# A change to a kernel

A Trainium2 kernel in raw Bass. Each change is traced through the code before it is run; then its result is given, and at the end why.

## The inputs

From the reference program:

~~~python
D_MODEL = 1024
BATCH = 1
SEQ = 256
DEPTH = 2
PLE_DIM = 256
HEAD_DIM = 64
DIFF_HEADS = 4
DSA_HEADS = 8
IDX_HEADS = 8
IDX_DIM = 64
TOPK_MAX = 256
N_GROUPS = 4
EXPERTS_PER_GROUP = 8
TOP_K_IN_GROUP = 2
D_EXPERT = 256
ROPE_THETA = 500000.0
ROT_DIM = HEAD_DIM // 4
Q_BLOCK = 128
LN_EPS = 1e-5
NEG_INF = -1e30
ALPHA = (2 * DEPTH) ** 0.25
BETA = (8 * DEPTH) ** -0.25
DIFF_WIDTH = DIFF_HEADS * 2 * HEAD_DIM
DSA_WIDTH = DSA_HEADS * HEAD_DIM
SPLIT_SIZES = (DIFF_WIDTH, DIFF_WIDTH, DIFF_WIDTH, DSA_WIDTH, DSA_WIDTH, DSA_WIDTH,
               IDX_HEADS * IDX_DIM, IDX_DIM, IDX_HEADS, D_MODEL, D_MODEL)
W_IN_COLS = sum(SPLIT_SIZES)
MLA_HEADS = 8
MLA_Q_RANK = 256
MLA_KV_RANK = 128
MLA_NOPE = 64
MLA_ROPE = 32
MLA_V = 64
MOBA_HEADS = 8
MOBA_HEAD_DIM = 64
MOBA_BLOCK = 256
MOBA_TOPK = 3
MOBA_Q_CHUNK = 32
RET_HEADS = 4
RET_QK_DIM = 64
RET_V_DIM = 128
RET_CHUNK = 128
RET_THETA = 10000.0
PARTIAL_ROPE_DIV = 4
ATTN_Q_BLOCK = 128
D_FF = 4 * D_MODEL
NORM_EPS = 1e-6
def setup_inputs(seed=0):
    out = dict(first_inputs(seed))
    for name, value in second_inputs(seed + 1).items():
        if name != "x":
            out[name + "_2"] = value
    return out
def setup_inputs(seed=0):
    import zlib
    import numpy as np
    out = dict(_drawn_inputs(seed))
    spreads = {}
    factors = {'diff_subln_g': 6.784,
     'b_route_group': 3.896,
     'b_route_expert': 4.376,
     'attn_norm_2': 2.962,
     'mla_q_norm_2': 8.0,
     'mla_kv_norm_2': 8.0,
     'ret_gn_w_2': 6.491,
     'ret_gn_b_2': 6.42,
     'final_norm_2': 7.451,
     'mlp_norm_2': 5.239}
    for name, (base, spread) in spreads.items():
        noise = np.random.default_rng([zlib.crc32(name.encode()), seed]).standard_normal(out[name].shape)
        drawn = base * np.exp(spread * noise) if base else spread * noise
        out[name] = __import__('jax').numpy.asarray(drawn.astype(out[name].dtype))
    for name, factor in factors.items():
        out[name] = (out[name] * factor).astype(out[name].dtype)
    return out
~~~

## The kernel

This version passes the check below. Parts that the changes do not touch are left out, as marked.

~~~python
import math
from contextlib import ExitStack
import numpy as np
import concourse.bass as bass
from concourse import mybir
F32 = mybir.dt.float32
F32R = mybir.dt.float32r
I32 = mybir.dt.int32
U32 = mybir.dt.uint32
ALU = mybir.AluOpType
ACT = mybir.ActivationFunctionType
AX = mybir.AxisListType
P = 128
S = 256
T = S // P
D = 1024
KD = D // P
DEPTH = 2
NG, EPG, NE, DE = 4, 8, 32, 256
NR = NG + NE
TOPK = 64
ALPHA = (2 * DEPTH) ** 0.25
LN_EPS = 1e-5
NORM_EPS = 1e-6
GN_EPS = 1e-5
NEG = -1e30
GONE = -3e38
MAGIC = 12582912.0
INDEX_STEPS = 8 + 1 + 2 * (TOPK // 8) + 2
ROUTE_STEPS, ROUTE_ACT = 29, (3, 14)
DFF = 4096
# ... lines 32 to 35 left out
BLK = 2048
RING = 3
PAIRS = 3
CAP = 64
SLOTS = 2 * S
WORDS = DEPTH * (D * (W1["gb"] + D) + 2 * 512 * D + D * D + D * (NG + NE) + 256 * D + D * D + NE * 3 * D * DE
                 + D * (W2["g2"] + D) + 256 * 768 + P * 1024 + 3 * 512 * D + D * D + 2 * D * DFF)
def offsets(table):
    at, out = 0, {}
    for name, n in table:
        out[name] = (at, n)
        at += n
    return out, at
COLS = [(n, l, m) for l in range(DEPTH) for n, m in
# ... lines 50 to 52 left out
COL_AT, COL_N = offsets([((n, l), m) for n, l, m in COLS])
ROWS = [(n, l) for l in range(DEPTH) for n in ("ln1_g", "ln1_b", "ln2_g", "ln2_b", "small")] + [("final_norm_2", None)]
SMALL = ["b_route_group", "b_route_expert", "diff_lambda"]
C_TABLE = [("ident", 128), ("caus", 128), ("invf", 8), ("iota8", 8), ("nhalf", 8)]
# ... lines 57 to 60 left out
C_AT, C_N = offsets(C_TABLE)
# ... lines 62 to 64 left out
CX_AT = {n: (C_N + a, m) for at in (C1_AT, C2_AT) for n, (a, m) in at.items()} | C_AT
def width(spec):
    return sum(kt * (c1 - c0) for _, _, _, kt, c0, c1 in spec)
def pos_of(i):
    return ((i % 2) + 2 * (i // 4)) * 2 + (i // 2) % 2
class Step:
    def __init__(self, kind, **fields):
        self.kind = kind
        self.l = self.i = self.u = self.name = self.c = self.t = self.src = None
        for name, value in fields.items():
            object.__setattr__(self, name, value)
class Plan:
    def __init__(self, order):
        self.order = order
        self.steps, self.specs = [], []
        self.owner = []
        self.turns = 0
        self.fetched, self.split_no, self.split_block = [], {}, []
        self.buffers = [(f"ring{i}", None) for i in range(RING)]
        self.lent = {f"ring{i}" for i in range(RING)}
        self.spare, self.pace, self.lead, self.todo = [], 1, 0, []
        self.owners = {}
    def add(self, kind, **fields):
        s = Step(kind, **fields)
        self.steps.append(s)
        return s
    def bank(self, owner):
        self.owner.append(owner)
        return len(self.owner) - 1
    def either(self):
        self.turns += 1
        return "act" if self.turns % 2 else "dve"
    def use(self, what, owner):
        self.owners.setdefault(what, []).append(owner)
        return len(self.owners[what]) - 1
    def now(self, what):
        return len(self.owners[what]) - 1
    def spread_out(self, n):
        for _ in range(min(n, len(self.spare))):
            kind, fields = self.spare.pop(0)
            self.add(kind, **fields)
    def no_more_than(self, n):
        self.spread_out(max(len(self.spare) - n, 0))
    def fill(self, n=1):
        for _ in range(min(n, len(self.todo))):
            self.todo.pop(0)()
    @staticmethod
    def is_raw(spec):
        return spec[0][0] == "w_exp_down"
    def lend(self, name, lender):
        self.lent.add(name)
        self.buffers.insert(0, (name, lender))
    def recall(self, *names):
        self.lent.difference_update(names)
        self.buffers = [b for b in self.buffers if b[0] in self.lent]
    def give_back(self, i):
        name = self.fetched[i]
        if name in self.lent:
            self.buffers.append((name, i))
    def take(self, *spec):
        spec = list(spec)
        self.spread_out(self.lead)
        i = len(self.specs)
        self.specs.append(spec)
        order = self.order
        raw = self.is_raw(spec)
        ahead = [] if order is None else [j for j in range(i + 1, min(i + 4, len(order))) if not self.is_raw(order[j])][:2 + raw]
        for j in [i] + ahead:
            while len(self.fetched) <= j:
                n = len(self.fetched)
                name, before = self.buffers.pop(0)
                self.fetched.append(name)
                self.add("fetch", i=n, spec=spec if order is None else order[n], buffer=name, before=before)
            at = spec if order is None else order[j]
            if not self.is_raw(at) and j not in self.split_no:
                m = self.split_no[j] = len(self.split_block)
                self.split_block.append(j)
                self.add("split", i=j, m=m, n=width(at), buffer=self.fetched[j])
                self.give_back(j)
        self.spread_out(self.pace)
        return i
    def release(self, i):
        if self.is_raw(self.specs[i]):
            self.give_back(i)
    def tok(self, name, l, c, spec, n, owner="act", **fields):
        i = self.take(spec)
        s = self.add("tok", name=name, l=l, c=c, i=i, n=n, u=self.bank(owner), spec=spec, **fields)
        self.release(i)
        return s
    def wide(self, w, name, l, c, c0, n, src, owner="act", row=None, **fields):
        u = []
        def block(h):
            i = self.take((w, (l if row is None else row,), 4 * h, 4, c0, c0 + n))
            if h == 0:
                u.extend(self.bank(owner) for _ in range(T))
            self.add("wide", name=name, l=l, c=c, h=h, n=n, i=i, u=u, src=src, **fields)
            self.release(i)
        return [lambda: block(0), lambda: block(1)]
    def columns(self, w, name, l, c0, n, src):
        for c in range(n // 512):
            for f in self.wide(w, name, l, c, c0 + 512 * c, 512, src):
                f()
    def turn(self, name, l, n, width_, **fields):
        for g in range(0, n, 4):
            owner = self.either()
            self.add("turn", name=name, l=l, g=g // 4, first=g, n=min(4, n - g), w=width_, owner=owner, u=self.bank(owner), **fields)
    def turn_split(self, name, l, n, at=0, **fields):
        for j in range(2 * at, 2 * at + n, 2):
            owner = "act" if name in ("ln1", "ln2", "o2") and j // 2 % 2 == 0 else "dve"
            self.add("turn_split", name=name, l=l, j=j // 2, n=min(2, 2 * at + n - j), u=self.bank(owner), **fields)
    def gates(self, w, l, g, c0, src):
        use = self.use("GT", "dve")
        def block(j):
            i = self.take((w, (l,), 0, KD, c0 + 256 * j, c0 + 256 * (j + 1)))
            self.add("gate", l=l, g=g, c=j, i=i, u=self.bank("act"), src=src, use=use)
            self.release(i)
        return [lambda j=j: block(j) for j in range(4)]
    def branch(self, w, l, src, g, fa):
        gt, xt = self.now("GT"), self.now("XT")
        def block(h):
            i = self.take((w, (l,), 0, 4, 512 * h, 512 * (h + 1)))
            self.add("branch", l=l, src=src, g=g, c=h, i=i, u=[self.bank("dve"), self.bank("dve")], fa=fa, gt=gt, xt=xt)
            self.release(i)
        return [lambda h=h: block(h) for h in range(2)]
# ... lines 189 to 206 left out
    def turn_p(self, att, l, t, heads, p):
        nk = t + 1
        pt = self.use("PT", "pe")
        groups = 1 if att == "ret" or (att == "diff" and t == 0) else 2
        per = heads // groups * nk
        for g in range(groups):
            for first in range(0, per, 4):
                owner = self.either()
                self.add("turn_p", name=att, l=l, t=t, g=g, first=g * per + first, n=min(4, per - first), owner=owner,
                         ends=g == groups - 1 and first + 4 >= per, u=self.bank(owner), p=p, pt=pt)
    def first_layer(self, l):
# ... lines 218 to 251 left out
        def diff_out():
            fa = self.use("FA", "pe")
            self.turn_split("oa", l, 4, o=self.now("O"), fa=fa)
            self.todo.extend(self.branch("w_branch_diff", l, "oa", "ga", fa))
            self.todo.extend(self.gates("w_in", l, "gb", W1["gb"], src))
# ... lines 257 to 271 left out
        gt = self.use("GT", "pe")
        for c in range(4):
            self.add("ple", l=l, c=c, i=i, u=self.bank("act"), gt=gt, fa=fa)
        self.release(i)
        u = len(self.owner) - 4
        xt = self.use("XT", "pe")
        for c in range(2):
            self.add("ple_out", l=l, c=c, u=u + c, gt=gt)
        for j in range(4):
            self.turn_split("ln1", l, 2, at=j, xt=xt)
            if j < 2:
                self.add("ple_out", l=l, c=2 + j, u=u + 2 + j, gt=gt)
        i = self.take(*((name, (l,), k, 1, 0, n) for k in range(KD) for name, n in (("w_route_group", NG), ("w_route_expert", NE))))
        self.add("router", l=l, i=i, u=self.bank("dve"))
        self.release(i)
        self.spare.extend(("route", dict(l=l, t=t, n=n)) for n in range(ROUTE_STEPS) for t in range(T))
        self.pace = 0
        blocks = [f for c in range(2) for f in self.wide("w_ple_gate", "ple_gate", l, c, 512 * c, 512, ("ln1", l))]
# ... lines 290 to 342 left out
    def down(self, l, e):
        i = self.take(("w_exp_down", (l, e // EPG, e % EPG), 0, 2, 0, D))
        self.add("down", l=l, e=e, i=i, u=self.bank("act"), pt=self.now("PT"), gt=self.now("GT"))
        self.release(i)
# ... lines 347 to 377 left out
        def ret_gate(j):
            i = self.take((w, (l,), 0, KD, W2["rg"] + 256 * j, W2["rg"] + 256 * (j + 1)))
            self.add("ret_gate", l=l, c=j, i=i, u=self.bank("dve"), src=src)
            self.release(i)
# ... lines 382 to 387 left out
        def mla_out():
            fa = self.use("FA", "pe")
            self.turn_split("o0", l, 4, o=self.now("O"), fa=fa)
            self.todo.extend(self.branch("w_branch_mla_2", l, "o0", "g0", fa))
            self.todo.extend(self.gates(w, l, "g1", W2["g1"], src))
# ... lines 393 to 420 left out
        xt = self.use("XT", "pe")
# ... lines 422 to 458 left out
    def __init__(self, sem, key, table, by=1):
        self.sem, self.key, self.table, self.by, self.n = sem, key, table, by, 0
        self.known = ("walked",) in table
    def inc(self, *names):
        self.n += self.by
        for name in names:
            self.table[self.key, name] = self.n
        return self.sem, self.by
    def at(self, name):
        if name[-1] == -1:
            return 0
        return self.table[self.key, name] if self.known else self.table.get((self.key, name), 1)
class Waiter:
    def __init__(self, eng):
        self.eng, self.passed = eng, {}
    def wait_ge(self, signal, *name):
        self.reach(signal, signal.at(name) if name else signal.n)
    def reach(self, signal, value):
        if self.passed.get(signal.key, 0) < value:
            self.eng.wait_ge(signal.sem, value)
            self.passed[signal.key] = value
def build(nc, plan, table, wts, rows, cols, consts, pos, x0, x0T, pT, out):
    ctx = ExitStack()
    with ctx:
        def sb(name, *shape, dt=F32):
            return ctx.enter_context(nc.sbuf_tensor(name, [P, *shape], dt))
        def signal(name, by=1):
            return Signal(ctx.enter_context(nc.semaphore(name)), name, table, by)
        pe_done, act_done, dve_done, pool_done = (signal(f"{n}_done") for n in ("pe", "act", "dve", "pool"))
        done = {"pe": pe_done, "act": act_done, "dve": dve_done, "pool": pool_done}
        hi_done, lo_done = signal("hi_done"), signal("lo_done")
        landed = {n: signal(f"landed_{n}", 16) for n in (*(f"ring{i}" for i in range(RING)), "PT", "H", "GT", "V0")}
        xt_in = [signal(f"xt{h}_in", 16) for h in range(2)]
        cst_in, pos_in, cst1_in, rows_in, cols_in, x_in, cst2_in, cst3_in = (
            signal(f"{n}_in", 16) for n in ("cst", "pos", "cst1", "rows", "cols", "x", "cst2", "cst3"))
        p_in = [signal(f"p{l}_in", 16) for l in range(DEPTH)]
        out_done = [signal(f"out{t}", 16) for t in range(T)]
        X = sb("X", T, D)
        XT = [sb(f"XT{i}", KD, S, dt=F32R) for i in "hl"]
        FA = sb("FA", 4096, dt=F32R)
        WS = [[sb(f"WS{i}{j}", BLK, dt=F32R) for i in "hl"] for j in range(PAIRS)]
        A = sb("A", 36 * 256)
        STA = A[:, 0:2048]
        STB = A[:, 2048:5120]
        QKT = A[:, 5120:9216]
        V = sb("V", 4096)
        SC = sb("SC", 8, S)
        PT = sb("PT", 8, 2, P)
        O = sb("O", T, 512)
        GT = sb("GT", KD, S)
        H = sb("H", T, D)
        TMP = sb("TMP", 1024)
        TMP2 = sb("TMP2", 1536)
        ring = [sb(f"ring{i}", BLK) for i in range(RING)]
        OHT = sb("OHT", 1024, dt=F32R)
        PR = sb("PR", 256)
        PC = sb("PC", COL_N)
        CST = sb("CST", C_N + max(C1_N, C2_N))
        sm = sb("sm", 512)
        comb = A[:, 3 * BLK:3 * BLK + T * NE].rearrange("p (t e) -> p t e", t=T)
        OH = sb("OH", 2, T, NE)
        MK = sb("MK", T, NE)
        PS = sb("PS", T, NE)
        OFF = sb("OFF", NE)
# ... lines 523 to 530 left out
        VT = V[:, 0:3072].rearrange("p (t c) -> p t c", t=T)
        SRG = V[:, 3072:4096].rearrange("p (k s) -> p k s", k=4)
        SCF = SC[:, :, :].rearrange("p h s -> p (h s)")
        PTF = PT[:, :, :, :].rearrange("p h k q -> p (h k q)")
        HF = H[:, :, :].rearrange("p t d -> p (t d)")
        GTF = GT[:, :, :].rearrange("p k s -> p (k s)")
        MG = HF.rearrange("p (k s) -> p k s", k=KD)
        PW = GTF.rearrange("p (t d) -> p t d", t=T)
        MGS = [FA[:, i * 2048:(i + 1) * 2048].rearrange("p (k s) -> p k s", k=KD) for i in range(2)]
        OTS = [FA[:, i * 1024:(i + 1) * 1024].rearrange("p (k s) -> p k s", k=4) for i in range(2)]
        CTS = [FA[:, 2048 + i * 768:2048 + (i + 1) * 768].rearrange("p (k s) -> p k s", k=3) for i in range(2)]
        PTS = [FA[:, i * 512:(i + 1) * 512].rearrange("p (k s) -> p k s", k=2) for i in range(2)]
        UT = MGS
        buffers = {"PT": PTF, "H": HF, "GT": GTF, "V0": V[:, 0:BLK]} | {f"ring{i}": ring[i][:, :] for i in range(RING)}
        scp = ctx.enter_context(nc.psum_tensor("scp", [P, 8, S], F32))
        bank = [ctx.enter_context(nc.psum_tensor(f"bank{i}", [P, 512], F32)) for i in range(4)]
        yv = scp[:, :, :].rearrange("p a s -> p (a s)").rearrange("p (t n) -> p t n", t=T)
        MIX_STATS = sm[:, 464:512].rearrange("p (t c) -> p t c", t=T)
        def const(name):
            a, n = CX_AT[name]
            return CST[:, a:a + n]
        def col(name, l, c):
            a, n = COL_AT[name, l]
            return PC[:, a + c:a + c + 1]
        def cs(n):
            return [const(f"{f}{n}").rearrange("p (t d) -> p t d", t=T) for f in "cs"]
        def half(v, i):
            return v[64 * (i % 2):64 * (i % 2) + 64, i // 2, :]
        def tm(u, n):
            return bank[u % 4][:, 0:T * n].rearrange("p (t n) -> p t n", t=T)
        def fm(u):
            return bank[u % 4][:, :].rearrange("p (m s) -> p m s", m=2)
        def cut(pair, *ix):
            return [p_[(slice(None), *ix)] for p_ in pair]
        def views(buf, spec):
            a, out_ = 0, []
            for _, _, _, kt, c0, c1 in spec:
                n = kt * (c1 - c0)
                out_.append(buf[:, a:a + n].rearrange("p (k n) -> p k n", k=kt))
                a += n
            return out_
        def halves(i):
            return [views(w, plan.specs[i])[0] for w in WS[plan.split_no[i] % PAIRS]]
        def freed(what, use):
            return done[plan.owners[what][use]]
        def emptied(u):
            return done[plan.owner[u]]
        ident = const("ident")
        IST = STB[:, 0:T * 640].rearrange("p (t c) -> p t c", t=T)
        IW = sm[:, 104:104 + 16].rearrange("p (t h) -> p t h", t=T)
        SST = STA.rearrange("p (t c) -> p t c", t=T)
        DST = STB[:, 0:2048].rearrange("p (t c) -> p t c", t=T)
        MST = SST
        CS = QKT[:, 0:T * 416].rearrange("p (t c) -> p t c", t=T)
        QS = STB[:, 0:1536].rearrange("p (t c) -> p t c", t=T)
        KS = STB[:, 1536:3072].rearrange("p (t c) -> p t c", t=T)
        KS4 = KS.rearrange("p t (h d) -> p t h d", h=8)
        RST = STB[:, 0:1024].rearrange("p (t c) -> p t c", t=T)
        IT = QKT[:, 0:5 * S].rearrange("p (k s) -> p k s", k=5)
        ST = QKT[:, 0:8 * S].rearrange("p (k s) -> p k s", k=8)
        DT = QKT[:, 8 * S:16 * S].rearrange("p (k s) -> p k s", k=8)
        QT = QKT[0:96, 0:8 * S].rearrange("p (k s) -> p k s", k=8)
        KT = QKT[0:96, 8 * S:16 * S].rearrange("p (k s) -> p k s", k=8)
        MT = QKT[:, 0:8 * S].rearrange("p (k s) -> p k s", k=8)
        RT = QKT[:, 8 * S:12 * S].rearrange("p (k s) -> p k s", k=4)
        XR = A[:, 5120:7168].rearrange("p (k s) -> p k s", k=KD)
        RC, RS = ropeb[:, 0], ropeb[:, 1]
        XG = A[:, 0:KD * (SLOTS + CAP)].rearrange("p (k s) -> p k s", k=KD)
        YC = A[:, KD * (SLOTS + CAP):2 * KD * (SLOTS + CAP)].rearrange("p (k s) -> p k s", k=KD)
        YS = [[v.rearrange("p (j d) -> p j d", j=4) for v in pair]
              for pair in ([x_[:, :, :].rearrange("p k s -> p (k s)") for x_ in XT], (FA[:, 0:2048], FA[:, 2048:4096]))]
        G = OHT[:, :].rearrange("p (t s) -> p t s", t=T)
        CT = OHT[:, :].rearrange("p (j q) -> p j q", j=4)
        XS = [FA[:, i * 2048:(i + 1) * 2048].rearrange("p (t d) -> p t d", t=T) for i in range(2)]
        XE = [FA[:, i * 1024:(i + 1) * 1024].rearrange("p (k s) -> p k s", k=KD) for i in range(2)]
        SE = [SCF[:, 1024 + i * 512:1536 + i * 512] for i in range(2)]
        HT = [TMP[:, i * P:(i + 1) * P].rearrange("p (f s) -> p f s", f=2) for i in range(2)]
        WSL = rt[:, 24:28]
        RL = [PTF[:, 0:8 * P].rearrange("p (h s) -> p h s", h=8), SC]
        OB = [O[:, t, :].rearrange("p (h d) -> p h d", h=4) for t in range(T)]
# ... lines 611 to 620 left out
        ROUTE = [{n: sm[:, b0 + a:b0 + a + m] for n, a, m in (
# ... lines 622 to 626 left out
        STAGED = {"iq": IST[:, :, 0:512], "sq": SST, "dq": DST[:, :, 0:512], "dk": DST[:, :, 512:1024],
                  "dv": VT[:, :, 512:1024], "sv": VT[:, :, 0:512], "cq": CS, "mq": MST[:, :, 0:512], "mk": MST[:, :, 512:1024],
                  "mv": VT[:, :, 512:1024], "rv": VT[:, :, 1024:1536], "rq": RST}
        TURNED = {"IT": (IST, IT), "ST": (SST, ST), "DT": (DST, DT), "QT": (QS, QT), "KT": (KS, KT), "MT": (MST, MT), "RT": (RST, RT)}
        HEADS = {"idx": (8, lambda i: half(IT, i), lambda i: IT[64 * (i % 2):64 * (i % 2) + 64, 4, :]),
# ... lines 632 to 636 left out
        PROBS = {"diff": (4, P, lambda i: SC[:, pos_of(2 * i), :], lambda i, k: VT[:, k, 512 + i * P:512 + (i + 1) * P]),
# ... lines 638 to 641 left out
        SCALE = {"diff": 0.125, "dsa": 0.125, "mla": 96 ** -0.5, "moba": 0.125}
        SPLIT = {"oa": (OTS, lambda t, c: O[:, t, c * P:(c + 1) * P]), "ob": (OTS, lambda t, c: O[:, t, c * P:(c + 1) * P]),
# ... lines 644 to 647 left out
        SCALED = {"oa": lambda l, c: col("diff_subln_g", l, 0), "attn": lambda l, c: col("attn_norm_2", l, c),
                  "mlp": lambda l, c: col("mlp_norm_2", l, c),
                  "ct": lambda l, c: col("mla_q_norm_2", l, c) if c < 2 else col("mla_kv_norm_2", l, 0)}
        SHIFTED = {"ln1": (lambda l, c: col("ln1_g", l, c), lambda l, c: col("ln1_b", l, c)),
                   "ln2": (lambda l, c: col("ln2_g", l, c), lambda l, c: col("ln2_b", l, c)),
                   "o2": (lambda l, c: col("ret_gn_w_2", l, c), lambda l, c: col("ret_gn_b_2", l, c))}
        NORMED = {"ln1": (X, H, LN_EPS, False, 64, 2), "ln2": (X, H, LN_EPS, False, 64, 2),
# ... lines 655 to 658 left out
        ROPE = {"iq": (IST.rearrange("p t (h d) -> p t h d", d=64), 10, 0, 8),
# ... lines 660 to 665 left out
        ROPE_CS = {"iq": (RC, RS), "sq": (RC, RS), "dq": (RC, RS), "kr": cs(32), "qs": cs(32), "mq": cs(16), "rq": cs(64)}
        CTF = OHT[:, :]
        IOTA = TMP2[:, 512:1024]
        def turn_dst(s):
            f = CTF if s.name == "CT" else TURNED[s.name][1].rearrange("p k s -> p (k s)")
            return f[:, s.first * P:(s.first + s.n) * P]
        def fa_free_or_xt(eng, s):
            what, use = ("XT", s.xt) if SPLIT[s.name][0] is XT else ("FA", s.fa)
            eng.wait_ge(freed(what, use - 1), what, use - 1)
        READY = {"IT": ("rope", "iq"), "ST": ("rope", "sq"), "DT": ("rope", "dq"), "QT": ("rope", "qs"), "KT": ("k_pe",),
                 "MT": ("rope", "mq"), "RT": ("scale_r",)}
        ROPED = {"iq": ("ik", 0), "sq": ("sq", 3), "dq": ("dk", 1), "kr": ("cq", 1), "qs": ("q_up", 2), "mq": ("mk", 1), "rq": ("rq", 1)}
        SCORED = {"idx": ["IT"], "diff": ["DT"], "dsa": ["ST"], "mla": ["QT", "KT"], "moba": ["MT"], "ret": ["RT"]}
        OUT_OF = {"oa": "diff", "ob": "dsa", "o0": "mla", "o1": "moba", "o2": "ret"}
        VALUES = {"diff": ("dv", 1), "dsa": ("sv", 1), "mla": ("kv_up", 3), "moba": ("mv", 1), "ret": ("rv", 1)}
        over = [{n: signal(f"over{l}_{n}") for n in ("pe", "dve", "act")} for l in range(DEPTH)]
        over_in = [[signal(f"over{l}_in{i}", 16) for i in range(3)] for l in range(DEPTH)]
        XA = V[:, KD * S:2 * KD * S].rearrange("p (k s) -> p k s", k=KD)
        TG = V[:, 0:T * D].rearrange("p (t d) -> p t d", t=T)
        OW = [A[:, i * BLK:(i + 1) * BLK] for i in range(3)]
        SG = [SCF[:, i * 512:(i + 1) * 512].rearrange("p (m s) -> p m s", m=2) for i in range(2)]
        HG = [SCF[:, 1024 + i * 512:1024 + (i + 1) * 512].rearrange("p (m s) -> p m s", m=2) for i in range(2)]
        CB = [O[:, i, 0:S] for i in range(2)]
        OVER_BANK = [("dve", "dve", "act")[n % 3] for n in range(3 * NE)]
# ... lines 690 to 706 left out
                def free(n):
                    if n >= 4:
                        pe.wait_ge(over[l][OVER_BANK[n - 4]], "bank", n - 4)
# ... lines 710 to 740 left out
        def overflow_scalar(e, l):
            yes = e.value_load(flag[0:1, 0:1], min_val=0, max_val=1)
            with e.If(yes > 0):
                act, o_act = Waiter(e), over[l]["act"]
                for x in range(NE):
                    act.wait_ge(over[l]["pe"], "bank", 3 * x)
                    if x >= 2:
                        act.wait_ge(over[l]["pe"], "down", x - 2)
                    nc.scalar.activation(SG[x % 2], fm(3 * x), ACT.Tanh, scale=0.5).then_inc(*o_act.inc(("SG", x)))
                    act.wait_ge(over[l]["pe"], "bank", 3 * x + 2)
                    nc.scalar.copy(CB[x % 2], bank[(3 * x + 2) % 4][:, 0:S]).then_inc(*o_act.inc(("bank", 3 * x + 2), ("CB", x)))
                act.wait_ge(over[l]["dve"], "end", l)
# ... lines 753 to 764 left out
                    nc.vector.scalar_tensor_tensor(sg, sg, 1.0, g, ALU.add, ALU.mult).then_inc(*o_dve.inc(("bank", 3 * x)))
                    dve.wait_ge(over[l]["pe"], "bank", 3 * x + 1)
                    dve.wait_ge(o_dve)
                    nc.vector.scalar_tensor_tensor(sg, sg, 0.5, u_, ALU.mult, ALU.mult).then_inc(*o_dve.inc(("bank", 3 * x + 1)))
# ... lines 769 to 808 left out
            def mm(dst, lhsT, rhs, start, stop):
                return nc.tensor.matmul(dst, lhsT, rhs, start=start, stop=stop)
            def mm3(dst, l_, r_, start, stop):
                mm(dst, l_[0], r_[0], start, False)
                mm(dst, l_[0], r_[1], False, False)
                return mm(dst, l_[1], r_[0], False, stop)
            def spread(dst, name, l, c0, n):
                m = 4 * len(ROWS)
                for c in range(c0, c0 + n, 256):
                    r, w = 4 * ROWS.index((name, l)) + c // 256, min(256, c0 + n - c)
                    last = mm(dst[:, c - c0:c - c0 + w], ident[0:m, r:r + 1].broadcast_to([m, P]), PR[0:m, 0:w], True, True)
                return last
            def bank_free(u):
                if u >= 4:
                    pe.wait_ge(emptied(u - 4), "bank", u - 4)
            def scp_free(use):
                if use:
                    pe.wait_ge(freed("scp", use - 1), "scp", use - 1)
            def turned(name, l):
                for u in plan.turned[name, l]:
                    pe.wait_ge(emptied(u), "bank", u)
# ... lines 830 to 1103 left out
        def blocks_free(m):
            return plan.split_block[m - PAIRS] if m >= PAIRS else -1
        @block.vector
        def vector_program(e):
# ... lines 1108 to 1134 left out
            def add_y(what, l, t, n, *names):
                x_ = X[:, t, n * 512:(n + 1) * 512]
                nc.vector.tensor_tensor(x_, x_, yv[:, t, n * 512:(n + 1) * 512], ALU.add).then_inc(*dve_done.inc(*names))
                dve.wait_ge(dve_done)
                nc.vector.bn_stats(MIX_STATS[:, t, n * 6:n * 6 + 6], x_).then_inc(*dve_done.inc(("added", what, l, n, t)))
# ... lines 1140 to 1144 left out
            for s in plan.steps:
# ... lines 1146 to 1242 left out
                    nc.vector.tensor_copy(prm, bank[u % 4][:, 0:292]).then_inc(*dve_done.inc(("bank", u)))
# ... lines 1244 to 1277 left out
                elif s.kind == "soft":
# ... lines 1279 to 1283 left out
                    for g in range(2):
# ... lines 1285 to 1292 left out
                        dve.wait_ge(dve_done)
                        nc.vector.tensor_scalar(nb[t][:, h], mx[:, h], -scale, None, ALU.mult).then_inc(
                            *dve_done.inc(("nb", s.name, l, t, g)))
                    if s.name == "diff":
# ... lines 1297 to 1326 left out
                    nc.vector.tensor_copy(dst, bank[u % 4][0:w, 0:s.n * P]).then_inc(*dve_done.inc(("bank", u)))
# ... lines 1328 to 1337 left out
                        nc.vector.tensor_copy(ob, bank[u % 4][:, :].rearrange("p (h d) -> p h d", h=4)).then_inc(*dve_done.inc(("bank", u)))
# ... lines 1339 to 1353 left out
                        dve.wait_ge(dve_done)
                        for h in range(8):
                            p_ = pos_of(h)
                            nc.vector.tensor_scalar(O[:, t, h * 64:(h + 1) * 64], bank[u % 4][:, h * 64:(h + 1) * 64],
                                                    rzs[t][:, p_:p_ + 1], None, ALU.mult).then_inc(
                                                        *dve_done.inc(("weighted", s.name, l, t), ("bank", u)))
                elif s.kind == "turn_split":
                    hi, lo = (v[:, 2 * s.j:2 * s.j + s.n, :] for v in SPLIT[s.name][0])
                    names = [(s.name, l, s.j)] + ([("x", l + 1, s.j)] if s.name == "ln2" else [])
                    if s.name in SHIFTED:
                        scale, bias = SHIFTED[s.name]
                        Y = (TMP, TMP2)[s.j % 2][:, 0:s.n * S]
                        if s.j % 2:
                            dve.wait_ge(pe_done, "bank", u)
                            dve.reach(dve_done, tmp_used)
                            if s.name == "ln1":
                                dve.wait_ge(lo_done, "p", l)
                            for k in range(s.n):
                                c = 2 * s.j + k
                                nc.vector.tensor_scalar(Y[:, k * S:(k + 1) * S], bank[u % 4][:, k * S:(k + 1) * S], scale(l, c), bias(l, c),
                                                        ALU.mult, ALU.add).then_inc(*dve_done.inc(("bank", u), ("y", s.name, l, s.j)))
                        if s.name == "o2":
                            for k in range(s.n):
                                if s.j % 2 == 0:
                                    dve.wait_ge(act_done, "y", s.name, l, s.j)
                                else:
                                    dve.wait_ge(dve_done, "y", s.name, l, s.j)
                                dve.wait_ge(dve_done, "ret_gate", l, 1)
                                y = Y[:, k * S:(k + 1) * S]
                                nc.vector.scalar_tensor_tensor(y, y, 0.5, SRG[:, 2 * s.j + k, :], ALU.mult, ALU.mult).then_inc(
                                    *dve_done.inc(("gated", l, s.j)))
                        dve.wait_ge(act_done, s.name, l, s.j)
                        nc.vector.tensor_tensor(lo, Y.rearrange("p (c s) -> p c s", c=s.n), hi.bitcast(F32), ALU.subtract).then_inc(
                            *dve_done.inc(*names))
                        tmp_used = dve_done.n
                    elif s.name in SCALED:
                        dve.wait_ge(act_done, s.name, l, s.j)
                        dve.wait_ge(cols_in, "all")
                        for k in range(s.n):
                            nc.vector.scalar_tensor_tensor(lo[:, k, :], bank[u % 4][:, k * S:(k + 1) * S], SCALED[s.name](l, 2 * s.j + k),
                                                           hi[:, k, :].bitcast(F32), ALU.mult, ALU.subtract).then_inc(
                                                               *dve_done.inc(("bank", u), *names))
                    else:
# ... lines 1397 to 1412 left out
                elif s.kind == "merged":
                    for j in range(4):
                        hi, lo = (v[:, 2 * j:2 * j + 2, :] for v in MGS)
                        dve.wait_ge(act_done, "merged", s.stage, l, j)
                        nc.vector.tensor_tensor(lo, MG[:, 2 * j:2 * j + 2, :], hi.bitcast(F32), ALU.subtract).then_inc(
                            *dve_done.inc(("merged", s.stage, l, j)))
                elif s.kind == "load_p":
# ... lines 1420 to 1461 left out
                elif s.kind == "route":
# ... lines 1463 to 1486 left out
                    elif n in (7, 20, 21):
                        at, dst = {7: (0, r_["oh"]), 20: (0, r_["h1"]), 21: (1, r_["h2"])}[n]
                        nc.vector.tensor_scalar(dst, const("iota8"), r_["fi"][:, at:at + 1], None, ALU.is_equal).then_inc(*dve_done.inc(name))
                    elif n == 8:
                        nc.vector.reciprocal(r_["gz"], r_["gz"]).then_inc(*dve_done.inc(name))
# ... lines 1492 to 1535 left out
                    nc.vector.tensor_copy(OFF[:, :], b[:, 96:128]).then_inc(*dve_done.inc(("bank", u)))
# ... lines 1537 to 1578 left out
                    nc.vector.scalar_tensor_tensor(h, h, 0.5, v[:, 1], ALU.mult, ALU.mult).then_inc(*dve_done.inc(("bank", u), ("HT", l, s.e)))
                elif s.kind == "slot_weights":
                    dve.wait_ge(pe_done, "bank", u)
                    nc.vector.tensor_copy(WSL, bank[u % 4][:, 0:4]).then_inc(*dve_done.inc(("bank", u), ("slot_weights", l)))
# ... lines 1583 to 1627 left out
                elif s.kind == "mlp_up":
                    hi, lo = (v[:, 2 * s.c:2 * s.c + 2, :] for v in UT)
                    dve.wait_ge(pool_done, "squared", l, s.q, s.c)
                    dve.wait_ge(act_done, "mlp_up", l, s.q, s.c)
                    nc.vector.tensor_tensor(lo, rq[s.c % 2], hi.bitcast(F32), ALU.subtract).then_inc(*dve_done.inc(("mlp_up", l, s.q, s.c)))
                    tmp_used = dve_done.n
                elif s.kind == "mlp_down" and s.q == 3 and s.c == 3:
# ... lines 1635 to 1645 left out
        def scalar_program(e):
            act = Waiter(e)
            first = {}
            def fa_free(fa):
                act.wait_ge(freed("FA", fa - 1), "FA", fa - 1)
            e.dma_start(XR[:, 0:4, :], x0T[:, 0:4, :]).then_inc(*xt_in[0].inc(("all",)))
            e.dma_start(CST[:, 0:C_N], consts[0:P * C_N].rearrange("(p n) -> p n", p=P)).then_inc(*cst_in.inc(("all",)))
            e.dma_start(posi[:, :], pos).then_inc(*pos_in.inc(("all",)))
            for h in range(2):
                act.wait_ge(xt_in[h], "all")
                nc.scalar.copy(XT[0][:, 4 * h:4 * h + 4, :], XR[:, 4 * h:4 * h + 4, :]).then_inc(*act_done.inc(("x0", h)))
            for s in plan.steps:
                l, i, u, t = s.l, s.i, s.u, s.t
                if s.kind == "split":
                    hi = WS[s.m % PAIRS][0]
                    for k in range(2):
                        c = slice(k * (s.n // 2), s.n // 2 if k == 0 else s.n)
                        act.wait_ge(landed[s.buffer], "block", i)
                        if blocks_free(s.m) >= 0:
                            act.wait_ge(pe_done, "read", blocks_free(s.m))
                        nc.scalar.copy(hi[:, c], buffers[s.buffer][:, c]).then_inc(*hi_done.inc(("half", i, k)))
                elif s.kind == "wide" and s.name == "ple_gate" and s.h:
                    for t in range(T):
                        act.wait_ge(pe_done, "bank", u[t])
                        nc.scalar.activation(TG[:, t, s.c * 512:(s.c + 1) * 512], bank[u[t] % 4][:, :], ACT.Tanh, scale=0.5).then_inc(
                            *act_done.inc(("bank", u[t]), ("ple_gate", l, 2 * s.c + 1)))
                elif s.kind == "tok":
# ... lines 1673 to 1689 left out
                elif s.kind == "relu":
# ... lines 1691 to 1693 left out
                    act.wait_ge(freed(what, s.rl - 1), what, s.rl - 1)
                    nc.scalar.activation(RL[t][:, :, 0:kl], scp[:, :, 0:kl], ACT.Relu, scale=0.125).then_inc(
                        *act_done.inc(("relu", l, t), ("scp", s.scp)))
                elif s.kind == "soft":
# ... lines 1698 to 1711 left out
                        act.wait_ge(dve_done, "k_pe", l)
                    nc.scalar.copy(turn_dst(s), bank[u % 4][0:w, 0:s.n * P]).then_inc(*act_done.inc(("bank", u)))
                elif s.kind == "turn_p" and s.owner == "act":
                    act.wait_ge(pe_done, "bank", u)
                    act.wait_ge(freed("PT", s.pt - 1), "PT", s.pt - 1)
                    nc.scalar.copy(PTF[:, s.first * P:(s.first + s.n) * P], bank[u % 4][:, 0:s.n * P]).then_inc(*act_done.inc(("bank", u)))
                elif s.kind == "turn_split":
                    hi = SPLIT[s.name][0][0][:, 2 * s.j:2 * s.j + s.n, :]
                    name = (s.name, l, s.j)
                    if s.name in SHIFTED:
                        scale, bias = SHIFTED[s.name]
                        Y = (TMP, TMP2)[s.j % 2][:, 0:s.n * S]
                        if s.j % 2 == 0:
                            act.wait_ge(pe_done, "bank", u)
                            act.wait_ge(cols_in, "all")
                            if s.j:
                                act.wait_ge(dve_done, s.name, l, s.j - 2)
                            for k in range(s.n):
                                c = 2 * s.j + k
                                nc.scalar.activation(Y[:, k * S:(k + 1) * S], bank[u % 4][:, k * S:(k + 1) * S], ACT.Identity,
                                                     scale=scale(l, c), bias=bias(l, c)).then_inc(*act_done.inc(("bank", u), ("y", *name)))
                        if s.name == "o2":
                            act.wait_ge(dve_done, "gated", l, s.j)
                        elif s.j % 2:
                            act.wait_ge(dve_done, "y", *name)
                        else:
                            act.wait_ge(act_done, "y", *name)
                        fa_free_or_xt(act, s)
                        nc.scalar.copy(hi, Y.rearrange("p (c s) -> p c s", c=s.n)).then_inc(*act_done.inc(name))
                    elif s.name in SCALED:
                        act.wait_ge(pe_done, "bank", u)
                        act.wait_ge(cols_in, "all")
                        fa_free_or_xt(act, s)
                        for k in range(s.n):
                            nc.scalar.activation(hi[:, k, :], bank[u % 4][:, k * S:(k + 1) * S], ACT.Copy,
                                                 scale=SCALED[s.name](l, 2 * s.j + k)).then_inc(*act_done.inc(name))
                    else:
                        act.wait_ge(pe_done, "bank", u)
                        fa_free_or_xt(act, s)
                        nc.scalar.copy(hi, bank[u % 4][:, 0:s.n * S].rearrange("p (c s) -> p c s", c=s.n)).then_inc(*act_done.inc(name))
                elif s.kind == "gate":
                    act.wait_ge(pe_done, "bank", u)
                    act.wait_ge(freed("GT", s.use - 1), "GT", s.use - 1)
                    nc.scalar.activation(GT[:, 2 * s.c:2 * s.c + 2, :], fm(u), ACT.Tanh, scale=0.5).then_inc(
                        *act_done.inc(("bank", u), ("gate", s.g, l, s.c)))
                elif s.kind == "merged":
# ... lines 1758 to 1762 left out
                elif s.kind == "load_p":
                    act.wait_ge(p_in[l], "all")
                    fa_free(s.fa)
                    nc.scalar.copy(PTS[0], TMP2[:, 0:512].rearrange("p (k s) -> p k s", k=2)).then_inc(*act_done.inc(("p", l)))
                elif s.kind == "normed":
# ... lines 1768 to 1770 left out
                    for c in range(s.n // step):
                        d, x = (v[:, 1, c * step:(c + 1) * step] for v in (dst, src))
                        if rms:
                            act.wait_ge(pool_done, "pow", s.name, l, 1)
                            nc.scalar.activation(d, x, ACT.Copy, scale=var).then_inc(*act_done.inc(("normed", s.name, l, c)))
                        else:
                            act.wait_ge(dve_done, "shift", s.name, l)
                            nc.scalar.activation(d, x, ACT.Identity, scale=var, bias=shift).then_inc(*act_done.inc(("normed", s.name, l, c)))
                elif s.kind == "ple_out":
                    act.wait_ge(pe_done, "bank", u)
                    act.wait_ge(freed("GT", s.gt - 1), "GT", s.gt - 1)
                    nc.scalar.copy(PW[:, :, s.c * 256:(s.c + 1) * 256], tm(u, 256)).then_inc(*act_done.inc(("bank", u), ("ple", l, s.c)))
                elif s.kind == "route" and s.n in ROUTE_ACT:
                    r_, name = ROUTE[t], ("route", l, t, s.n)
                    act.wait_ge(dve_done, "route", l, t, s.n - 1)
                    if s.n == ROUTE_ACT[0]:
                        nc.scalar.activation(r_["gp"][:, 0:NG], lg[:, t, 0:NG], ACT.Exp, bias=r_["gmx"], accum_out=r_["gz"]).then_inc(
                            *act_done.inc(name))
                    else:
                        nc.scalar.activation(r_["e8"], r_["e8"], ACT.Exp, bias=r_["emx"], accum_out=r_["es"]).then_inc(*act_done.inc(name))
                elif s.kind == "gather":
                    act.wait_ge(pe_done, "bank", u)
                    nc.scalar.activation(XG[:, s.c, 0:SLOTS], bank[u % 4][:, :], ACT.Identity, scale=col("ln1_g", l, s.c),
                                         bias=col("ln1_b", l, s.c)).then_inc(*act_done.inc(("bank", u)))
                elif s.kind == "tokens_of":
                    act.wait_ge(dve_done, "offsets", l)
# ... lines 1797 to 1804 left out
                elif s.kind == "turn_h":
                    act.wait_ge(pe_done, "bank", u)
                    nc.scalar.activation(HT[s.e % 2], bank[u % 4][:, 0:2 * CAP].rearrange("p (f s) -> p f s", f=2), ACT.Tanh, scale=0.5).then_inc(
                        *act_done.inc(("silu", l, s.e)))
                elif s.kind == "expert" and s.c:
                    act.wait_ge(pe_done, "bank", u)
                    nc.scalar.copy(SE[s.e % 2], bank[u % 4][:, :]).then_inc(*act_done.inc(("bank", u), ("SE", l, s.e)))
                elif s.kind == "x_hi":
                    fa_free(s.fa)
                    act.wait_ge(dve_done, "normed", "ln1", l, 1)
                    for t in range(T):
                        nc.scalar.copy(XS[0][:, t, :], H[:, t, :]).then_inc(*act_done.inc(("xs", l, t)))
                elif s.kind == "turn_ys":
                    act.wait_ge(pe_done, "bank", u)
                    act.wait_ge(dve_done, "slot_weights", l)
                    act.wait_ge(pool_done, "kept", l)
                    nc.scalar.activation(YS[s.n][0][:, s.j, :], bank[u % 4][:, :], ACT.Copy, scale=WSL[:, s.j:s.j + 1]).then_inc(
                        *act_done.inc(("YS", l, s.n, s.j)))
                elif s.kind == "down":
# ... lines 1824 to 1843 left out
                elif s.kind == "ret_gate":
                    act.wait_ge(pe_done, "bank", u)
                    nc.scalar.activation(SRG[:, 2 * s.c:2 * s.c + 2, :], fm(u), ACT.Tanh, scale=0.5).then_inc(*act_done.inc(("ret_gate", l, s.c)))
                elif s.kind == "mlp_up":
                    r_, n = ru[s.c % 2], 4 * s.q + s.c - 2
# ... lines 1849 to 1855 left out
                elif s.kind == "final":
                    act.wait_ge(dve_done, "out", 1)
                    e.dma_start(out[1], H[:, 1, :]).then_inc(*out_done[1].inc(("all",)))
                    act.wait_ge(out_done[1], "all")
        @block.gpsimd
        def gpsimd_program(e):
            pool = Waiter(e)
            def power(groups, base, name):
                var = sm[:, base:base + 2 * groups].rearrange("p (g c) -> p g c", c=2)[:, :, 1]
                pool.wait_ge(cst_in, "all")
                pool.wait_ge(dve_done, "var", *name)
                nc.gpsimd.tensor_tensor(var, var, const("nhalf")[:, 0:groups], ALU.pow).then_inc(*pool_done.inc(("pow", *name)))
# ... lines 1868 to 1920 left out
    at = np.arange(S, dtype=np.float64)[:, None]
    ret = np.concatenate([gamma ** at, gamma ** -at * 0.125], 1)
    c["ret"] = ret.reshape(T, P, 8).transpose(1, 0, 2).reshape(P, -1)
    def inv(dim, theta):
        return (np.float32(1.0) / (np.float32(theta) ** (np.arange(0, dim, 2, dtype=np.float32) / np.float32(dim)))).astype(np.float32)
# ... lines 1926 to 1939 left out
def kernel(**inputs):
# ... lines 1941 to 1957 left out
    def program(table):
        nc = _bacc.Bacc("TRN2", target_bir_lowering=False, num_devices=1, dynamic_dma_scratch_size=1024)
        args = {n: nc.dram_tensor(n, v.shape, _mybir.dt.from_np(v.dtype), kind="ExternalInput").ap() for n, v in arrays.items()}
        out = nc.dram_tensor("out", (T, P, D), _mybir.dt.float32, kind="ExternalOutput").ap()
        build(nc, plan, table, out=out, **args)
        return nc
# ... lines 1964 to 1968 left out
    at = 0
# ... lines 1970 to 1981 left out
~~~

## The check

Each version is built for the chip and then run in the instruction-level simulator with its race detector on. The run must end, and the outputs must be finite and agree with the reference within bounds. A version can fail by a data race, a semaphore race, a deadlock, NaN or inf, wrong values, a read of memory that it has not written, or a refusal by the build. The simulator fills memory that was never written with NaN and refuses most reads of bytes that still belong to an earlier tile.

## Change 1, to the kernel above

~~~diff
--- before.py
+++ after.py
@@ -170,7 +170,7 @@
             self.add("turn", name=name, l=l, g=g // 4, first=g, n=min(4, n - g), w=width_, owner=owner, u=self.bank(owner), **fields)
     def turn_split(self, name, l, n, at=0, **fields):
         for j in range(2 * at, 2 * at + n, 2):
-            owner = "act" if name in ("ln1", "ln2", "o2") and j // 2 % 2 == 0 else "dve"
+            owner = "act" if name == "o2" and j // 2 % 2 == 0 else "dve"
             self.add("turn_split", name=name, l=l, j=j // 2, n=min(2, 2 * at + n - j), u=self.bank(owner), **fields)
     def gates(self, w, l, g, c0, src):
         use = self.use("GT", "dve")
@@ -1363,7 +1363,8 @@
                     if s.name in SHIFTED:
                         scale, bias = SHIFTED[s.name]
                         Y = (TMP, TMP2)[s.j % 2][:, 0:s.n * S]
-                        if s.j % 2:
+                        if s.j % 2 or s.name != "o2":
+                            dve.wait_ge(cols_in, "all")
                             dve.wait_ge(pe_done, "bank", u)
                             dve.reach(dve_done, tmp_used)
                             if s.name == "ln1":
@@ -1383,6 +1384,8 @@
                                 nc.vector.scalar_tensor_tensor(y, y, 0.5, SRG[:, 2 * s.j + k, :], ALU.mult, ALU.mult).then_inc(
                                     *dve_done.inc(("gated", l, s.j)))
                         dve.wait_ge(act_done, s.name, l, s.j)
+                        if s.name != "o2":
+                            names.append(("bank", u))
                         nc.vector.tensor_tensor(lo, Y.rearrange("p (c s) -> p c s", c=s.n), hi.bitcast(F32), ALU.subtract).then_inc(
                             *dve_done.inc(*names))
                         tmp_used = dve_done.n
@@ -1721,6 +1724,15 @@
                     if s.name in SHIFTED:
                         scale, bias = SHIFTED[s.name]
                         Y = (TMP, TMP2)[s.j % 2][:, 0:s.n * S]
+                        if s.name != "o2":
+                            act.wait_ge(pe_done, "bank", u)
+                            act.wait_ge(cols_in, "all")
+                            fa_free_or_xt(act, s)
+                            for k in range(s.n):
+                                c = 2 * s.j + k
+                                nc.scalar.activation(hi[:, k, :], bank[u % 4][:, k * S:(k + 1) * S], ACT.Identity,
+                                                     scale=scale(l, c), bias=bias(l, c)).then_inc(*act_done.inc(name))
+                            continue
                         if s.j % 2 == 0:
                             act.wait_ge(pe_done, "bank", u)
                             act.wait_ge(cols_in, "all")
@@ -1730,12 +1742,7 @@
                                 c = 2 * s.j + k
                                 nc.scalar.activation(Y[:, k * S:(k + 1) * S], bank[u % 4][:, k * S:(k + 1) * S], ACT.Identity,
                                                      scale=scale(l, c), bias=bias(l, c)).then_inc(*act_done.inc(("bank", u), ("y", *name)))
-                        if s.name == "o2":
-                            act.wait_ge(dve_done, "gated", l, s.j)
-                        elif s.j % 2:
-                            act.wait_ge(dve_done, "y", *name)
-                        else:
-                            act.wait_ge(act_done, "y", *name)
+                        act.wait_ge(dve_done, "gated", l, s.j)
                         fa_free_or_xt(act, s)
                         nc.scalar.copy(hi, Y.rearrange("p (c s) -> p c s", c=s.n)).then_inc(*act_done.inc(name))
                     elif s.name in SCALED:
~~~

### Trace

1. The diff in order.
   - Hunk 1, `turn_split` in the plan: the owner of `ln1` and `ln2` banks becomes "dve" for every j. `o2` keeps its alternation.
   - Hunk 2, vector program: the `tensor_scalar` from `bank[u % 4]` into `Y` (TMP for even j, TMP2 for odd j) now runs for every j of ln1/ln2, with an added `dve.wait_ge(cols_in, "all")`.
   - Hunk 3, vector program: the subtraction's increment also records `("bank", u)` for ln1/ln2.
   - Hunk 4, scalar program: for ln1/ln2, ACT writes `hi` (in XT[0]) straight from the bank with Identity, scale and bias, then `continue`s.
   - Hunk 5, scalar program: the waits on `"y"` from both engines disappear. Only the `"gated"` wait remains, for o2.

2. Hunk 1, bank ownership. PE's `bank_free(u)` waits on `emptied(u - 4)`, which is now `dve_done` at name `("bank", u)`. `Signal.inc` stores `self.table[self.key, name] = self.n`, so the last increment with that name wins. For one step with s.n = 2, DVE makes three increments: at some base b, the k=0 scalar gives b+1, k=1 gives b+2, and the subtraction gives b+3. The stored value is b+3.
   Could PE overwrite the bank while ACT still reads it? The subtraction follows `dve.wait_ge(act_done, s.name, l, s.j)`, and the table keeps the second ACT increment of that name. So b+3 implies that both ACT reads are complete. PE reuse is covered.

3. Hunk 4, operands and target. For j=0 the ACT instructions read columns 0:256 and 256:512 of the bank and write hi[:,0,:] and hi[:,1,:], each [128, 256]. For j=3 the channels are c=6 and 7. Scale and bias are [P,1] columns of PC, guarded by `cols_in`. Identity with such pointers is the form the gather step already issues on ACT. `fa_free_or_xt` still precedes the XT write. ACT does not add ("bank", u) to act_done, which agrees with the new owner. This hunk closes in itself.

4. Hunk 2, the scratch before the write. Even-j TMP was written by ACT, which waited for DVE's subtraction at j-2. Now DVE writes it after `dve.reach(dve_done, tmp_used)`. After j=0, `tmp_used` is the count of the j=0 subtraction. At j=1 that wait passes it, at j=2 it passes j=1's subtraction, and at j=3 it passes j=2's. TMP reuse between consecutive steps is therefore ordered. The first assignment of `tmp_used`, before the first ln1, lies in lines left out (1108–1144 and others), so nothing is concluded about that. For ln1 the wait on `lo_done` "p" now also covers even j, which only adds order for TMP2's loaded data.

5. Hunk 2 with hunk 5: who orders the write of Y before its read? The DVE sequence for ln1, j=0 is:
   - wait `pe_done` for bank u, and reach `tmp_used`;
   - `tensor_scalar(Y[:, 0:256], ...)`, increment to b+1;
   - `tensor_scalar(Y[:, 256:512], ...)`, increment to b+2;
   - the `if s.name == "o2"` block is skipped;
   - `dve.wait_ge(act_done, "ln1", l, 0)`;
   - `tensor_tensor(lo, Y..., hi.bitcast(F32), ALU.subtract)`, which reads all 512 columns of Y.
   No `dve.wait_ge(dve_done)` stands between the second write and the read.

6. Does the wait on `act_done` cover it indirectly? Before the change it did: for odd j ACT waited `act.wait_ge(dve_done, "y", *name)`, copied Y into hi and then signalled. For even j ACT itself produced Y and signalled afterwards. Thus DVE's wait on `(name, l, j)` implied a finished Y. After the change ACT's chain is `pe_done`, `cols_in`, the XT-free wait, and two activations out of the bank. None of them depends on this step's DVE count. ACT's signal can arrive while `tensor_scalar` is still in flight or its result has not landed. The chain through `act_done` no longer reaches Y.

7. Does being on one engine supply the order? The Trainium skill's Vector engine page says that the drain between operations does not make a same-engine read-after-write safe, and that a reader of the tail of a tile just written saw stale columns without a semaphore. The kernel's own style agrees: `add_y` puts `dve.wait_ge(dve_done)` between its add and the `bn_stats` that reads the result. Here the k=1 half, Y[:, 256:512], is written by the immediately preceding DVE instruction. The suspicion stands: an unordered write and read of TMP at j=0 and 2, and of TMP2 at j=1 and 3, in ln1 and ln2. The `tmp_used` wait at the next step comes after the read, too late for it.

8. Hunks 2 and 4 together: PSUM access. ACT waits `pe_done` on bank u and reads `bank[u % 4]`; DVE waits the same `pe_done` and reads the same bank, all 128 partitions. DVE's wait on ACT comes after its own bank reads, and ACT no longer waits for DVE. So the two engines may read one bank at once. The PSUM page of the Trainium skill counts two engines reading one bank and quadrant at once as a collision, reads against reads included. The SCALED branch differs: there DVE waits `act_done` before reading the bank. This is a second unordered pair, whose actual overlap depends on timing.

9. Could there be a deadlock or wrong semaphore counts? ACT's new branch waits only on PE, `cols_in` and XT release; DVE then waits ACT; PE waits DVE. There is no cycle in the printed lines. For o2 the remaining ACT wait on "gated" is the one it had, and the owner alternation is unchanged. The mathematics is also unchanged: hi is the rounded affine value and lo is the affine value minus hi, with at most a small difference between the engines' arithmetic.

10. Weighing. The read of Y without any wait on DVE's own writes is missing order on every schedule, and first occurs at the first ln1 step. The concurrent bank reads are a further conflict in the same step. Counts, bank release and operands hold. The forecast is a data race reported on Y (or on the shared bank), before any value comparison. What remains in doubt is how the detector treats same-engine pairs and read-read pairs.

Verdict before the run: it fails with a data race (chance of passing: 7 in 100).

### Result

The version failed with a data race.

~~~text
PsumBankConflict: PSUM bank conflict (core 0): DVE READ(bank0) and the earlier Activation READ(bank0) both use PSUM bank 4, partitions 0-31, and nothing orders them: the earlier instruction is Activation instruction #162 and engine DVE is only synchronized with Activation instructions through #159.
Prior Instruction I-22174 : ACT Activation out=[dt.float32r@XTh_set+256:[[2048, 128], [1, 256]]] in=[dt.float32@bank0_set+256:[[512, 128], [1, 256]], dt.float32@PC_set+9:[[120, 128], [1, 1]], dt.float32@PC_set+1:[[120, 128], [1, 1]], 0] func=ActivationFunctionType.Identity  update:S[act_done]++1
Current Instruction I-16735 : DVE TensorScalarPtr wait:S[lo_done]>=67 out=[dt.float32@TMP_set:[[1024, 128], [1, 256]]] in=[dt.float32@bank0_set:[[512, 128], [1, 256]], dt.float32@PC_set:[[120, 128], [1, 1]], dt.float32@PC_set+8:[[120, 128], [1, 1]]] op0=AluOpType.mult reverse0=False op1=AluOpType.add reverse1=False apply_transpose=False is_tensor_scalar_addr=False is_scalar_tensor_tensor=False is_tensor_tensor_scan=False negate_second_output=False  update:S[dve_done]++1
~~~

## Trying a fix

Step 8 found it: Activation #162 (I-22174, k=1, XTh_set+256) and DVE I-16735 (k=0, into TMP_set) read bank0, PSUM bank 4; DVE knows Activation only through #159. The repair orders both bank reads and the Y dependence of steps 5 to 7.

~~~diff
--- before.py
+++ after.py
@@ -1365,4 +1365,6 @@
                         Y = (TMP, TMP2)[s.j % 2][:, 0:s.n * S]
                         if s.j % 2 or s.name != "o2":
+                            if s.name != "o2":
+                                dve.wait_ge(act_done, s.name, l, s.j)
                             dve.wait_ge(cols_in, "all")
                             dve.wait_ge(pe_done, "bank", u)
@@ -1386,4 +1388,5 @@
                         dve.wait_ge(act_done, s.name, l, s.j)
                         if s.name != "o2":
+                            dve.wait_ge(dve_done, "y", s.name, l, s.j)
                             names.append(("bank", u))
                         nc.vector.tensor_tensor(lo, Y.rearrange("p (c s) -> p c s", c=s.n), hi.bitcast(F32), ALU.subtract).then_inc(
~~~

For ln1 and ln2, DVE now starts its bank reads after both ACT reads, and subtracts after both halves of Y. ACT's branch waits for nothing from this DVE step, so no cycle arises; o2, whose ACT copy waits for "gated", is exempt. The early ACT wait also orders older ACT uses of TMP. The remaining risk is an older TMP access in a left-out line that tmp_used does not cover. Chance of passing: 88 in 100.

The patched version passed the check.

The run confirms that both added waits together pass the check; neither was tested alone, and the patched version was not run on a chip. The patch cures the bank conflict and adds the order that the read of `Y` lacked, with no wait beyond those two dependences. It gives up the overlap of the two engines' bank reads, and keeps ACT's direct write of `hi` for ln1 and ln2. The printed o2 path needs neither wait.

## Why change 1 failed

The rule is the Trainium skill's PSUM page: ScalarE and VectorE reads of one bank and quadrant that overlap raise `PSUM_COLLISION` and mostly return wrong data. The original kernel gave each ln1/ln2 bank one reader, ACT for even j and DVE for odd j. A chip would be harmed whenever the reads overlap, which depends on timing: both follow one PE signal, and in ln1 DVE also waits for `lo_done`; not run.

The trace in hindsight. Step 8 decided it: same `pe_done`, same bank, reads against reads.

Step 3's "This hunk closes in itself" came too early. Operands and owner fit, but the hunk's bank read is the reported prior access.

Step 10 calls the bank pair "a further conflict in the same step" behind `Y`. It is met first: DVE's k=0 bank read precedes the subtraction that reads `Y`.

The read of `Y` without a wait on DVE's own writes, steps 5 to 7, rests on the Vector page; the message does not reach it. The patched version waits on `"y"` before the subtraction, so its pass does not show whether the checker would have reported the missing wait.

The doubt about read-read pairs is settled for two engines on one PSUM bank and quadrant when nothing orders them: the checker reports them. The same-engine doubt stays open.

To carry over. When a change lets a second engine access a PSUM bank and quadrant that another engine uses, for example to read it directly instead of a copy in SBUF, check that the waits order the two engines' accesses themselves, since even two reads collide if they overlap. Check too whether the removed copy's waits also ordered a write and read on one engine.
